# A change to a kernel

A Trainium2 kernel in raw Bass. Each change is traced through the code before it is run; then its result is given, and at the end why.

## The inputs

From the reference program:

~~~python
D_MODEL = 1024
BATCH = 1
SEQ = 512
DEPTH = 1
DEC_BATCH = 8
DEC_SEQ = 4
PAST_LEN = 512
PAGE_SIZE = 128
MIX_WIDTH = D_MODEL
HG_HEADS = 4
HG_DIM = (MIX_WIDTH // 2) // HG_HEADS
HG_WIDTH = HG_HEADS * HG_DIM
HG_CHUNK = 32
MB_HEADS = 8
MB_DIM = (MIX_WIDTH - HG_WIDTH) // MB_HEADS
MB_WIDTH = MB_HEADS * MB_DIM
MB_BLOCK = 256
MB_TOPK = 3
MB_QBLK = 64
IN_WIDTHS = (HG_WIDTH, HG_WIDTH, HG_WIDTH, HG_WIDTH, MB_WIDTH, MB_WIDTH, MB_WIDTH)
IN_PROJ = sum(IN_WIDTHS)
MEM_LEN = 256
XA_HEADS = 4
XA_DIM = D_MODEL // XA_HEADS
N_GROUPS = 4
EXP_PER_GROUP = 8
N_EXPERTS = N_GROUPS * EXP_PER_GROUP
EXP_TOPK = 2
D_EXPERT = D_MODEL
MOE_BLK = 128
RMS_EPS = 1e-6
kernel_name = 'hymba_hgrn2_moba_hmoe_step'
~~~

The reference program's inputs, by name, type and shape:

~~~text
x_prompt: float32 [1, 512, 1024]
x_sample: float32 [8, 4, 1024]
state_hgrn: float32 [1, 8, 4, 128, 128]
cache_moba_k: float32 [1, 40, 128, 8, 64]
cache_moba_v: float32 [1, 40, 128, 8, 64]
cache_mem_k: float32 [1, 8, 256, 4, 256]
cache_mem_v: float32 [1, 8, 256, 4, 256]
page_table: int32 [8, 4]
mem_prompt: float32 [1, 256, 1024]
g_mix: float32 [1, 1024]
w_in: float32 [1, 1024, 3584]
hg_lb: float32 [2, 512]
hg_norm: float32 [1, 128]
w_out: float32 [1, 1024, 1024]
g_cross: float32 [1, 1024]
g_mem: float32 [1, 1024]
w_xq: float32 [1, 1024, 1024]
w_xk: float32 [1, 1024, 1024]
w_xv: float32 [1, 1024, 1024]
w_xo: float32 [1, 1024, 1024]
g_ffn: float32 [1, 1024]
w_grp: float32 [1, 1024, 4]
b_grp: float32 [1, 4]
w_exp: float32 [1, 1024, 32]
b_exp: float32 [1, 32]
w1: float32 [1, 32, 1024, 1024]
w3: float32 [1, 32, 1024, 1024]
w2: float32 [1, 32, 1024, 1024]
g_final: float32 [1024]
~~~

## The kernel

This version passes the check below. Parts that the changes do not touch are left out, as marked.

~~~python
from contextlib import ExitStack
import numpy as np
import concourse.bass as bass
from concourse import mybir
F32 = mybir.dt.float32
U32 = mybir.dt.uint32
I32 = mybir.dt.int32
ACT = mybir.ActivationFunctionType
ALU = mybir.AluOpType
AX = mybir.AxisListType.X
P = 128
D = 1024
KC = D // P
SEQ = 512
NT = SEQ // P
NB, NQ = 8, 4
NS = NB * NQ
TOK = SEQ + NS
TILES = [(i, P) for i in range(NT)] + [(NT, NS)]
HG, HD = 4, 128
# ... lines 21 to 23 left out
PAGE, NPG, NPHYS = 128, 4, 40
PAST = NPG * PAGE
XH, XD, MEM = 4, 256, 256
MT = MEM // P
# ... lines 28 to 72 left out
OUTS = [("y_prompt", (1, SEQ, D)), ("y_sample", (NB, NQ, D)), ("hg_prompt", (1, 1, HG, HD, HD)),
        ("mk_prompt", (1, 1, SEQ, MB, MD)), ("mv_prompt", (1, 1, SEQ, MB, MD)),
        ("xk_prompt", (1, 1, MEM, XH, XD)), ("xv_prompt", (1, 1, MEM, XH, XD)),
# ... lines 76 to 86 stand in the diff
    def add(eng, *name):
        jobs.append((name, eng))
    def turned(what, tiles):
        for i, _ in tiles:
            add("A", what, i, 0)
            add("V", what, i, 1)
    def all_of(eng, what, numbers=range(5)):
        for n in numbers:
            add(eng, what, n)
# ... lines 96 to 120 stand in the diff
        if h < MB:
# ... lines 122 to 165 left out
    def summed(what, turn, samples):
        for i, _ in TILES:
            add("V", what, 0, i)
# ... lines 169 to 187 stand in the diff
        for c in range(5):
# ... lines 189 to 216 left out
class Banks:
# ... lines 218 to 227 left out
        self.filled = sem("psum_filled")
        self.emptied = {"A": sem("act_emptied"), "V": sem("dve_emptied")}
    def bank(self, *name):
        return self.psum[self.number[name] % RING]
    def wait_filled(self, eng, *name):
        eng.wait_ge(self.filled, self.number[name] + 1)
    def wait_emptied(self, eng, *name):
        who = self.jobs[self.number[name]][1]
        eng.wait_ge(self.emptied[who], self.rank[name] + 1)
# ... lines 237 to 242 left out
    def empties(self, ins, *name):
        ins.then_inc(self.emptied[self.jobs[self.number[name]][1]], 1)
class Steps:
    def __init__(self, sem):
        self.sem, self.n = sem, 0
# ... lines 248 to 253 left out
def step_kernel(nc, a):
    with ExitStack() as ctx:
        def sb(name, shape, dt=F32):
            return ctx.enter_context(nc.sbuf_tensor(name, shape, dt))
        def sem(name):
            return ctx.enter_context(nc.semaphore(name))
        ring = sb("ring", [P, 12, 2, D])
        r_x = sb("r_x", [P, 5 * D])
        r_h = sb("r_h", [P, KC * TOK])
        r_mix = sb("r_mix", [P, KC * TOK])
        r_c = sb("r_c", [P, 16 * TOK])
        gain = sb("gain", [P, D])
        ident = sb("ident", [P, P])
# ... lines 267 to 275 left out
        before = sb("before", [P, P])
# ... lines 277 to 299 left out
        tok_rows = nc.dram_tensor("tok_rows", [TOK, D], F32, kind="Internal").ap()
        out_rows = nc.dram_tensor("out_rows", [NBLK * CAP, D], F32, kind="Internal").ap()
        def part(buf, at, *shape):
            n = int(np.prod(shape))
            v = buf[:, at:at + n]
            if len(shape) == 1:
                return v
            names = "abcd"[:len(shape)]
            kw = {c: s for c, s in zip(names[1:], shape[1:])}
            return v.rearrange(f"p ({' '.join(names)}) -> p {' '.join(names)}", **kw)
        flat = ring[:, :, :, :].rearrange("p a b n -> p (a b n)")
        W0, KV, TAIL = 0, 8192, 16384
        wslot = [part(flat, W0 + 4096 * n, KC, 512) for n in range(2)]
        xr = part(r_x, 0, 5, D)
        hT = part(r_h, 0, KC, TOK)
        mixT = part(r_mix, 0, KC, TOK)
        hn = [part(r_c, D * n, D) for n in range(2)]
        qh = part(r_c, 0, HG, TOK)
        fk = part(r_c, 4 * TOK, HG, TOK)
        mqT = part(r_c, 8 * TOK, 4, TOK)
        mkT = part(r_c, 12 * TOK, 4, TOK)
        vh = part(flat, TAIL, 5, 512)
        gh = part(flat, TAIL + 2560, 5, 512)
        mv = part(flat, TAIL + 5120, NT, 512)
        kds = part(flat, TAIL + 7168, 512)
        mkn = part(r_mix, 0, 5, 512)
# ... lines 326 to 340 left out
        s0 = part(r_h, 0, NB, HG, HD)
        kdx = part(r_x, 0, NB, 512)
# ... lines 343 to 349 stand in the diff
        ptS = part(r_c, TOK, NPG, P)
        ptn = part(r_c, TOK + 512, P)
# ... lines 352 to 357 left out
        memkT = part(flat, TAIL + 6144, KC, MEM)
        qT = part(r_c, 0, KC, TOK)
# ... lines 360 to 366 stand in the diff
        xptS = part(r_mix, MEM, MT, P)
# ... lines 368 to 390 left out
        J = Banks(nc, psum, sem)
        x_in = [sem(f"x{i}_in") for i in range(5)]
        gain0_in, gain_in = sem("gain0_in"), sem("gain_in")
        const_in = sem("const_in")
        page_in = sem("pages_in")
# ... lines 396 to 404 stand in the diff
        rooted = sem("rooted")
        normed = sem("normed")
# ... lines 407 to 413 left out
        qx_done = sem("qx_done")
# ... lines 415 to 421 left out
        out_mk, out_mv, out_s, out_mem, out_s0 = (sem(f"out_{n}") for n in ("mk", "mv", "s", "mem", "s0"))
        rows_out = [sem(f"rows{n}_out") for n in range(2)]
# ... lines 424 to 438 left out
        CONSTS = [(ident, "c_ident"), (maskd, "c_maskd"), (masko, "c_masko"), (masks, "c_masks"),
# ... lines 440 to 447 left out
        def rows(i):
            return P if i < NT else NS
        def tok(i):
            return slice(P * i, P * i + rows(i))
# ... lines 452 to 462 stand in the diff
            return w_moe[m][e][256 * q:256 * (q + 1), :].rearrange("(a p) n -> p a n", p=P)
        def load_pages(eng, dst, pool_name, b, s):
            for j in range(NPG):
                page = eng.value_load(a["page_table"][b:b + 1, j:j + 1], min_val=0, max_val=NPHYS - 1)
                src = a[pool_name][0][bass.ds(page, 1)].rearrange("a r h d -> (a r) (h d)")
                eng.dma_start(dst[:, j, :], src).then_inc(s, 16)
        @block.sync
        def _(sp):
            for i in range(NT):
                sp.dma_start(xr[:, i, :], x_rows[:, i, :]).then_inc(x_in[i], 16)
                if i == 0:
                    sp.dma_start(gain[:, :], a["g_mix"].to_broadcast([P, D])).then_inc(gain0_in, 16)
            sp.dma_start(xr[0:NS, NT, :], x_samp).then_inc(x_in[NT], 16)
            def weights(tag):
                n = WPOS[tag]
                name, col, _ = WBLOCKS[n]
                if n >= 2:
                    J.wait_filled(sp, *last[WBLOCKS[n - 2][2]])
                src = a[name][0].rearrange("(k p) n -> p k n", p=P)[:, :, 512 * col:512 * (col + 1)]
                sp.dma_start(wslot[n % 2], src).then_inc(w_in[n % 2], 16)
            def value_pages(g):
                for b in range(4 * g, 4 * g + 4):
                    load_pages(sp, vbuf[b % 4], "cache_moba_v", b, v_in)
            def mem_values(g):
# ... lines 487 to 499 stand in the diff
            for tag in ("xq0", "xq1", "xo0", "xo1"):
                weights(tag)
            J.wait_filled(sp, "XOs", 0, 1)
            mem_values(1)
            J.wait_filled(sp, "XOs", 1, 1)
# ... lines 505 to 511 stand in the diff
            with sp.Fori(1, NE) as e:
                for r in range(12):
                    sp.wait_ge(w_used, 12 * e + (r - 11))
                    sp.dma_start(ring[:, r, :, :], moe_chunk(r, e)).then_inc(wm_in[r], 16)
            sp.wait_ge(routed, 1)
            n_ov = sp.value_load(ovi[0:1, 0:1], min_val=0, max_val=XBLK)
            with sp.If(n_ov > 0):
                with sp.Fori(0, XBLK // 2) as j:
                    with sp.If(2 * j < n_ov):
                        for u in range(2):
                            ex = sp.value_load(ovi[0:1, bass.ds(2 * j + (u + 1), 1)], min_val=0, max_val=NE - 1)
                            for r in range(12):
                                sp.wait_ge(w_used, 24 * j + (12 * (NE + u) + r - 11))
                                sp.dma_start(ring[:, r, :, :], moe_chunk(r, ex)).then_inc(wm_in[r], 16)
            for i, r in TILES:
                sp.wait_ge(normed, 18 + i)
                sp.dma_start(y_rows[:, i, :] if i < NT else y_samp, yg[i][0][0:r, :]).then_inc(fin_out, 16)
# ... lines 529 to 535 stand in the diff
            pool.dma_start(lbl[:, :, :], a["hg_lb"].rearrange("l (h k) -> k l h", k=HD),
                           allow_slow_non_contiguous=True).then_inc(const_in, 16)
            pool.dma_start(ghn[:, :], a["hg_norm"].to_broadcast([P, HD])).then_inc(const_in, 16)
# ... lines 539 to 541 left out
            pool.dma_start(out_rows[NE * CAP:, :].rearrange("(p r) (c d) -> p (r c) d", p=P, d=P),
                           zeros[:, :].unsqueeze(1).to_broadcast([P, n, P])).then_inc(zeros_out, 16)
            pool.wait_ge(normed, 5)
            pool.memset(part(r_x, 0, 2048), 0.0).then_inc(zeroed, 1)
            pool.memset(part(flat, KV + 7 * TOK + 3 * P, 3 * SEQ), 0.0).then_inc(zeroed, 1)
# ... lines 547 to 552 left out
            J.wait_filled(pool, "hgT", NT)
# ... lines 554 to 579 stand in the diff
            pool.dma_start(wr[:, :, NG:36], a["w_exp"][0].rearrange("(k p) n -> p k n", p=P)).then_inc(rtw_in, 16)
            pool.dma_start(rt["bias"][:, 0:NG], a["b_grp"].to_broadcast([P, NG])).then_inc(rtw_in, 16)
            pool.dma_start(rt["bias"][:, NG:36], a["b_exp"].to_broadcast([P, NE])).then_inc(rtw_in, 16)
            pool.wait_ge(normed, 17)
            pool.dma_start(gain[:, :], a["g_final"].to_broadcast([P, D])).then_inc(gain_in, 16)
            pool.wait_ge(routed, 1)
            pool.wait_ge(rows_out[0], 48)
            pool.wait_ge(rows_out[1], 32)
# ... lines 588 to 607 left out
        def _(act):
# ... lines 609 to 615 left out
            def norm_root(n, src):
                r = src.shape[0]
                rstd_root(n, src, D, hn[n % 2][0:r, :])
            def evac(out, *name, view=None):
                J.wait_filled(act, *name)
                src = J.bank(*name)
# ... lines 622 to 634 stand in the diff
                s = J.bank("hf", c)
# ... lines 636 to 641 left out
            for c in range(5):
                J.wait_filled(act, "hq", c)
                if c >= 2:
                    J.wait_emptied(act, "hq", c - 2)
                n = SEQ if c < 4 else 128
# ... lines 647 to 655 stand in the diff
                act.activation(hgt["tb"], hgt["ta"], ACT.Exp).then_inc(hga, 1)
# ... lines 657 to 661 left out
                act.activation(hgt["dec"], hgt["dec"], ACT.Exp).then_inc(hga, 1)
# ... lines 663 to 683 stand in the diff
                s = J.bank("mq", c)
                if c < 4:
                    ins = act.activation(mqT[:, c, 0:SEQ], s, ACT.Copy, scale=MD ** -0.5)
                else:
# ... lines 688 to 695 stand in the diff
                else:
# ... lines 697 to 711 stand in the diff
                    ins = act.activation(gh[:, i, :], J.bank("hg", i), ACT.Exp, scale=-1.0)
                else:
                    for n in range(4):
# ... lines 715 to 720 stand in the diff
                evac(kds[0:NS, HD * h:HD * (h + 1)], "kds", h, view=lambda s: s[0:NS, 0:HD])
# ... lines 722 to 732 left out
            def turn_heads(i):
                evac(mixT[:, 0:HG, tok(i)], "hgT", i,
                     view=lambda s: s.rearrange("p (h t) -> p h t", h=HG)[:, :, 0:rows(i)])
# ... lines 736 to 770 left out
            for n in range(4):
                dst = (memk, memv)[n // 2]
# ... lines 773 to 808 left out
# ... lines 809 to 824 stand in the diff
# ... lines 825 to 877 left out
# ... lines 878 to 896 stand in the diff
            act.activation(rt["ex"], rt["ex"], ACT.Exp).then_inc(r_exp, 1)
            def pair(j):
                first = isinstance(j, int)
                act.wait_ge(xt_full, j + 1)
                act.activation(xT[:, 4:8, :], psum[1].rearrange("p (k t) -> p k t", k=4), ACT.Copy).then_inc(xt_free, 1)
# ... lines 902 to 938 left out
        def _(dve):
            st = Steps(v_step)
            def v(ins):
                st.did(ins)
                st.settle(dve)
            def evac(out, *name, view=None):
                J.wait_filled(dve, *name)
                src = J.bank(*name)
                J.empties(dve.tensor_copy(out, view(src) if view else src), *name)
# ... lines 948 to 955 left out
            def norm_scale(n, src, out):
                r = src.shape[0]
                dve.wait_ge(rooted, n + 1)
# ... lines 959 to 968 stand in the diff
# ... lines 969 to 982 left out
# ... lines 983 to 995 stand in the diff
# ... lines 996 to 1016 left out
                st.did(dve.tensor_tensor(cut(t["dec"], CH, 0, SEQ), b32[:, :, CH - 1:CH].to_broadcast([P, NCH, CH]),
                                         b32, ALU.subtract))
# ... lines 1019 to 1024 stand in the diff
# ... lines 1025 to 1034 left out
            def weights_inside(h):
                J.wait_filled(dve, "attd", h)
                J.empties(dve.copy_predicated(att[:, h, :], maskd[:, :].bitcast(U32), J.bank("attd", h)), "attd", h)
                J.wait_filled(dve, "atto", h)
                J.wait_emptied(dve, "attd", h)
                s = J.bank("atto", h)
                a4 = att[:, h, :].rearrange("p (c j u) -> p j c u", j=CH // SUB, u=SUB)
                for j in range(3):
                    st.did(dve.copy_predicated(a4[:, j + 1], masko[:, P * j:P * (j + 1)].bitcast(U32)
                                               .rearrange("p (c u) -> p c u", u=SUB),
                                               s[:, P * j:P * (j + 1)].rearrange("p (c u) -> p c u", u=SUB)))
                J.empties(dve.copy_predicated(atts[0:NS, NS * h:NS * (h + 1)],
                                              masks[:, 0:NS].bitcast(U32), s[0:NS, 3 * P:3 * P + NS]), "atto", h)
            def gated(i):
# ... lines 1049 to 1054 left out
                    ins = dve.tensor_tensor(g, J.bank("hg", i)[0:r, :], g, ALU.mult)
# ... lines 1056 to 1058 left out
                        ins = dve.tensor_tensor(g[:, c], J.bank("hg", i)[NS * n:NS * (n + 1), 0:P], g[:, c], ALU.mult)
                J.empties(ins, "hg", i)
# ... lines 1061 to 1073 stand in the diff
                    J.wait_filled(dve, "o", (n - 5) // 4)
                if n:
                    J.wait_emptied(dve, "U", n - 1)
                for h in range(HG):
                    u = J.bank("U", n)[:, HD * h:HD * (h + 1)]
                    dst = state[:, (n + 1) % 6, h, :]
# ... lines 1080 to 1206 left out
            def add_rows(tag, half, i):
# ... lines 1208 to 1211 left out
                else:
                    for n in range(4):
# ... lines 1214 to 1243 stand in the diff
            dve.wait_ge(gain_in, 32)
# ... lines 1245 to 1311 left out
            mem_keys_turned(7)
# ... lines 1313 to 1320 stand in the diff
                J.wait_filled(dve, "logit", i)
                J.empties(dve.tensor_tensor(lg[0:r, i, :], rt["bias"][0:r, :], J.bank("logit", i)[0:r, 0:36], ALU.add),
                          "logit", i)
            dve.wait_ge(gain_in, 48)
# ... lines 1325 to 1328 left out
            J.wait_emptied(dve, "logit", NT)
# ... lines 1330 to 1473 left out
        def _(pe):
            def turn(what, i, n, ready):
                r = rows(i)
                pe.wait_ge(normed, ready)
                for half in range(2):
                    J.wait_free(pe, what, i, half)
                    s = J.bank(what, i, half)
                    for k in range(4):
                        ins = pe.transpose(s[:, P * k:P * k + r], hn[n % 2][0:r, P * (4 * half + k):P * (4 * half + k + 1)],
                                           ident[0:r, 0:r])
                    J.fills(ins, what, i, half)
            def weights(tag):
                n = WPOS[tag]
                pe.wait_ge(w_in[n % 2], 16 * (n // 2 + 1))
                return wslot[n % 2]
# ... lines 1489 to 1494 left out
            def features_out(what, *key, chunks=range(5)):
                w = weights(what if not key else f"xq{key[0]}")
                for c in chunks:
                    if c == 0:
                        J.wait_free(pe, what, *key, "rows")
                        J.fills(quarters(J.bank(what, *key, "rows"), NT, w, hT), what, *key, "rows")
                    J.wait_free(pe, what, *key, c)
                    s = J.bank(what, *key, c)
                    if c < 4:
                        for k in range(KC):
                            ins = pe.matmul(s, w[:, k, P * c:P * (c + 1)], hT[:, k, 0:SEQ], start=(k == 0), stop=(k == KC - 1))
                    else:
                        J.wait_emptied(pe, what, *key, "rows")
                        ins = pe.transpose(s[:, 0:P], srows[:, :], ident[:, :])
                    J.fills(ins, what, *key, c)
            def rows_of(name, i, w, lhs):
                J.wait_free(pe, *name)
                if i == NT:
                    J.fills(quarters(J.bank(*name), i, w, lhs), *name)
                    return
                for k in range(KC):
                    ins = pe.matmul(J.bank(*name), lhs[:, k, tok(i)], w[:, k, :], start=(k == 0), stop=(k == KC - 1))
                J.fills(ins, *name)
            def weights_inside(h):
# ... lines 1519 to 1526 left out
                for j in range(3):
                    for i in range(NT):
                        c = slice(P * j + NS * i, P * j + NS * (i + 1))
                        pe.matmul(s[:, c], kb[j][:, tok(i)], hgt["qo"][:, c], start=True, stop=True)
# ... lines 1531 to 1548 stand in the diff
                s = J.bank("mkT", c)
                for n in range(4):
                    if c < 4:
                        ins = pe.transpose(s[:, P * n:P * (n + 1)], mkn[:, n, P * c:P * (c + 1)], ident[:, :])
# ... lines 1553 to 1571 stand in the diff
                for i in range(NT):
# ... lines 1573 to 1664 left out
            for n in range(4):
# ... lines 1666 to 1671 left out
                if n == 1:
                    for c in range(4):
# ... lines 1674 to 1676 left out
                        for m in range(4):
                            k, i = 2 * c + m // 2, m % 2
# ... lines 1679 to 1689 stand in the diff
                if b0 == 4:
                    pe.wait_ge(sc_free, 1)
                J.wait_emptied(pe, "KT", b0 + 1, 2)
                J.wait_emptied(pe, "KT", b0 + 1, 3)
# ... lines 1694 to 1752 left out
            sample_out(1)
# ... lines 1754 to 1774 stand in the diff
            summed("x1", "o", mixT, "h2T", 7, lambda: out_turned(1), ("OsT", 1))
            J.wait_emptied(pe, "h2T", NT, 0)
            J.wait_emptied(pe, "h2T", NT, 1)
            for half in range(2):
                features_out("xq", half)
            for c in range(5):
                J.wait_emptied(pe, "xq", 1, c)
            J.wait_emptied(pe, "memKT", 2)
            J.wait_emptied(pe, "memKT", 3)
            for h in range(XH + 1):
# ... lines 1785 to 1792 left out
                if h:
# ... lines 1794 to 1801 left out
                    for c in range(2):
                        J.wait_free(pe, "XOT", g, c)
                        for k in range(MT):
                            ins = pe.matmul(J.bank("XOT", g, c), memv[:, k, P * (2 * g + c):P * (2 * g + c + 1)], xpt[g % 2][:, k, :],
# ... lines 1806 to 1817 stand in the diff
# ... lines 1818 to 1820 left out
                J.wait_emptied(pe, "XKT", b0 + 1, 2)
                J.wait_emptied(pe, "XKT", b0 + 1, 3)
# ... lines 1823 to 1868 left out
# ... lines 1869 to 1876 stand in the diff
                J.wait_emptied(pe, "h3T", i, 1)
                for k in range(KC):
                    ins = pe.matmul(J.bank("logit", i)[0:rows(i), 0:36], hT[:, k, tok(i)], wr[:, k, :], start=(k == 0), stop=(k == KC - 1))
                J.fills(ins, "logit", i)
# ... lines 1881 to 1973 left out
~~~

## The check

Each version is built for the chip and then run in the instruction-level simulator with its race detector on. The run must end, and the outputs must be finite and agree with the reference within bounds. A version can fail by a data race, a semaphore race, a deadlock, NaN or inf, wrong values, a read of memory that it has not written, or a refusal by the build. The simulator fills memory that was never written with NaN and refuses most reads of bytes that still belong to an earlier tile. The race detector takes semaphore waits and drains, with what follows from them, as order. Queue order serves between TensorE's matmuls and transposes, except in the row-tile case below; on another engine it does not order a compute instruction's write after an earlier compute instruction's read, whatever the distance. It also counts as data races, when nothing orders them, two engines on one PSUM bank and 32-partition quadrant, reads included; two matmuls from different row tiles of one tiling mode into one bank and quadrant; and two Pool instructions in which different Q7 cores both read or both write the same 16 partitions, the cores being counted from each operand's start partition. A wait on an engine's compute instruction covers its earlier compute instructions. Most reads of SBUF or PSUM bytes last written under another tensor's name are refused, padding included.

## Change 1, to the kernel above

~~~diff
--- before.py
+++ after.py
@@ -76,11 +76,12 @@
         ("hg_sample", (1, NB, HG, HD, HD)), ("mk_sample", (1, NB, NQ, MB, MD)),
         ("mv_sample", (1, NB, NQ, MB, MD))]
 IN = {"hq": 0, "hf": 1, "hi": 2, "hg": 3, "mq": 4, "mk": 5, "mv": 6}
-WBLOCKS = [("w_in", IN[n], n) for n in ("hf", "hq", "mk", "mq", "mv", "hi", "hg")] + \
+WBLOCKS = [("w_in", IN[n], n) for n in ("mk", "hf", "hq", "mq", "mv", "hi", "hg")] + \
           [("w_xk", 0, "xk0"), ("w_xk", 1, "xk1"), ("w_xv", 0, "xv0"), ("w_xv", 1, "xv1"),
            ("w_out", 0, "o0"), ("w_out", 1, "o1"), ("w_xq", 0, "xq0"), ("w_xq", 1, "xq1"),
            ("w_xo", 0, "xo0"), ("w_xo", 1, "xo1")]
 WPOS = {n: i for i, (_, _, n) in enumerate(WBLOCKS)}
+LAST_HALF = [NT] + list(range(NT))
 RING = 6
 def plan_jobs():
     jobs = []
@@ -96,25 +97,26 @@
     def weights_inside(h):
         add("V", "attd", h)
         add("V", "atto", h)
-    turned("hT", TILES)
+    for i, _ in TILES:
+        turned("hT", TILES[i:i + 1])
+        if i:
+            add("A", "mk", i - 1)
+    add("A", "mk", NT)
     add("A", "hf", "rows")
     all_of("A", "hf")
     add("A", "hq", "rows")
     all_of("V", "hq")
-    all_of("A", "mk")
     add("A", "mq", "rows")
-    all_of("A", "mq", [0])
+    all_of("A", "mq")
+    all_of("A", "mkT")
     weights_inside(0)
-    all_of("A", "mq", [1, 2, 3, 4])
-    all_of("A", "mkT")
+    all_of("A", "mv")
     weights_inside(1)
-    all_of("A", "mv")
-    all_of("A", "hi", [0])
+    all_of("A", "hi")
     weights_inside(2)
-    all_of("A", "hi", [1, 2, 3, 4])
-    all_of("V", "hg", [0])
+    all_of("V", "hg", [0, 1, 2])
     weights_inside(3)
-    all_of("V", "hg", [1, 2, 3, 4])
+    all_of("V", "hg", [3, 4])
     all_of("A", "kdn", range(HG))
     all_of("A", "kds", range(HG))
     def moba_step(h):
@@ -169,19 +171,19 @@
             if i == 0:
                 for name in samples:
                     add("V", *name)
-        for i, _ in TILES:
+        for n, i in enumerate(LAST_HALF):
             add("V", what, 1, i)
-            if i >= 2:
-                turned(turn, TILES[i - 2:i - 1])
-            if what == "x2" and i == NT:
-                add("V", "logit", 0)
-                add("V", "logit", 1)
-        for i in (NT - 1, NT):
-            turned(turn, TILES[i:i + 1])
-            if what == "x2":
-                add("V", "logit", i - 1)
-        if what == "x2":
-            add("V", "logit", NT)
+            if n >= 2:
+                turned(turn, [(LAST_HALF[n - 2], 0)])
+        logit = [("logit", i) for i in LAST_HALF] if what == "x2" else []
+        for name in logit[:2]:
+            add("V", *name)
+        for n in (NT - 1, NT):
+            turned(turn, [(LAST_HALF[n], 0)])
+            for name in logit[n - 1:n]:
+                add("V", *name)
+        for name in logit[NT:]:
+            add("V", *name)
     summed("x1", "h2T", [("OsT", 1)])
     for half in range(2):
         add("A", "xq", half, "rows")
@@ -343,7 +345,7 @@
         qx = part(r_x, 4096, HG, NB * NS)
         pb = [[part(flat, KV + 512 * (4 * n + i), SEQ) for i in range(NT)] for n in range(2)]
         pt = [part(flat, KV + 4096 + 2048 * n, NT, SEQ) for n in range(2)]
-        kbuf = [part(r_x, 2048 * n, NPG, 512) for n in range(2)]
+        kbuf = [part(r_x, 0, NPG, 512), part(r_x, 2048, NPG, 512), part(r_c, 8 * TOK, NPG, 512)]
         vbuf = [part(flat, KV + 2048 * n, NPG, 512) for n in range(4)]
         kT = [part(r_h, 2048 * n, 4, PAST) for n in range(2)]
         sx = part(r_c, 0, PAST + NS)
@@ -360,7 +362,7 @@
         oT = part(r_c, 8 * TOK, KC, TOK)
         xp = [part(r_mix, 1024 * n, NT, MEM) for n in range(2)]
         xpt = [part(r_mix, 2048 + 1024 * n, MT, SEQ) for n in range(2)]
-        xkbuf = [part(flat, TAIL + 2048 * n, MT, D) for n in range(2)]
+        xkbuf = [part(flat, TAIL + 2048 * n, MT, D) for n in range(3)]
         xvbuf = [part(flat, KV + 2048 * n, MT, D) for n in range(4)]
         xkT = [part(r_h, 2048 * n, KC, MEM) for n in range(2)]
         xsx = part(r_mix, 0, MEM)
@@ -396,9 +398,9 @@
         w_in = [sem(f"wslot{n}_in") for n in range(2)]
         mem_in = sem("mem_in")
         s0_in = sem("s0_in")
-        k_in = [sem(f"k{n}_in") for n in range(2)]
+        k_in = [sem(f"k{n}_in") for n in range(3)]
         v_in = sem("v_in")
-        xk_in = [sem(f"xk{n}_in") for n in range(2)]
+        xk_in = [sem(f"xk{n}_in") for n in range(3)]
         xv_in = sem("xv_in")
         xr_in = sem("xr_in")
         rtw_in = sem("router_weights_in")
@@ -452,11 +454,11 @@
         last = {"hf": ("hf", 4), "hq": ("hq", 4), "mk": ("mk", 4), "mq": ("mq", 4), "mv": ("mv", 4),
                 "hi": ("hi", 4), "hg": ("hg", 4)}
         for n in range(2):
-            last[f"o{n}"] = ("x1", n, 4)
+            last[f"o{n}"] = ("x1", n, (NT, LAST_HALF[-1])[n])
             last[f"xk{n}"] = ("mem", n, 1)
             last[f"xv{n}"] = ("mem", 2 + n, 1)
             last[f"xq{n}"] = ("xq", n, 4)
-            last[f"xo{n}"] = ("x2", n, 4)
+            last[f"xo{n}"] = ("x2", n, (NT, LAST_HALF[-1])[n])
         w_moe = [a["w1"][0], a["w3"][0], a["w2"][0]]
         def moe_chunk(r, e):
             m, q = (r % 2, r // 2) if r < 8 else (2, r - 8)
@@ -487,13 +489,25 @@
                 for b in range(4 * g, 4 * g + 4):
                     sp.dma_start(xvbuf[b % 4], a["cache_mem_v"][0][b].rearrange("(m p) h d -> p m (h d)", p=P))\
                         .then_inc(xv_in, 16)
-            for tag in ("hf", "hq", "mk", "mq", "mv", "hi", "hg", "xk0", "xk1"):
+            def key_pages(b):
+                load_pages(sp, kbuf[b % 3], "cache_moba_k", b, k_in[b % 3])
+            for tag in ("mk", "hf", "hq", "mq", "mv", "hi", "hg", "xk0", "xk1"):
                 weights(tag)
             J.wait_filled(sp, "OT", 3)
             value_pages(0)
+            J.wait_emptied(sp, "Us", NB - 1)
+            key_pages(0)
+            key_pages(1)
+            sp.wait_ge(qx_done, 1)
+            key_pages(2)
             for tag in ("xv0", "xv1", "o0", "o1"):
                 weights(tag)
+            for b in range(3, 7):
+                J.wait_filled(sp, "KT", b - 3, 3)
+                key_pages(b)
             J.wait_filled(sp, "Os", 0)
+            J.wait_filled(sp, "KT", 4, 3)
+            key_pages(7)
             value_pages(1)
             J.wait_filled(sp, "Os", 1)
             mem_values(0)
@@ -505,7 +519,7 @@
             for r in range(4, 12):
                 sp.dma_start(ring[:, r, :, :], moe_chunk(r, 0)).then_inc(wm_in[r], 16)
             for half in range(2):
-                J.wait_filled(sp, "x2", half, NT)
+                J.wait_filled(sp, *last[f"xo{half}"])
                 slot = WPOS[f"xo{half}"] % 2
                 for r in (2 * slot, 2 * slot + 1):
                     sp.dma_start(ring[:, r, :, :], moe_chunk(r, 0)).then_inc(wm_in[r], 16)
@@ -529,7 +543,9 @@
             sp.wait_ge(fin_out, 80)
         @block.gpsimd
         def _(pool):
-            for buf, name in CONSTS[:8] + CONSTS[8:]:
+            for n, (buf, name) in enumerate(CONSTS):
+                if n == 1:
+                    pool.wait_ge(x_in[NT], 16)
                 full = buf[:, :] if len(buf.shape) == 2 else buf[:, :, :].rearrange("p a b -> p (a b)")
                 q = page_in if name == "c_ident" else const_in
                 pool.dma_start(full, a[name]).then_inc(q, 16)
@@ -554,26 +570,22 @@
             pool.dma_start(gain[:, :], a["g_mem"].to_broadcast([P, D])).then_inc(gain_in, 16)
             J.wait_emptied(pool, "Us", NB - 1)
             pool.dma_start(a["hg_sample"][0].rearrange("b h k v -> k b h v"), s0).then_inc(out_s0, 16)
-            for b in range(2):
-                load_pages(pool, kbuf[b], "cache_moba_k", b, k_in[b])
             pool.wait_ge(normed, 7)
             pool.dma_start(gain[:, :], a["g_cross"].to_broadcast([P, D])).then_inc(gain_in, 16)
-            for b in range(2, NB):
-                J.wait_filled(pool, "KT", b - 2, 3)
-                load_pages(pool, kbuf[b % 2], "cache_moba_k", b, k_in[b % 2])
             J.wait_filled(pool, "KT", NB - 1, 3)
             pool.dma_start(xr[:, 0:NT, :], x_rows).then_inc(xr_in, 16)
             pool.dma_start(xr[0:NS, NT, :], x_samp).then_inc(xr_in, 16)
             J.wait_filled(pool, "mem", 3, 1)
             pool.wait_ge(out_mem, 32)
             for b in range(NB):
-                if b >= 2:
-                    if b == 2:
-                        pool.wait_ge(normed, 12)
-                        pool.dma_start(gain[:, :], a["g_ffn"].to_broadcast([P, D])).then_inc(gain_in, 16)
-                    J.wait_filled(pool, "XKT", b - 2, 3)
-                pool.dma_start(xkbuf[b % 2], a["cache_mem_k"][0][b].rearrange("(m p) h d -> p m (h d)", p=P))\
-                    .then_inc(xk_in[b % 2], 16)
+                if b == 2:
+                    pool.wait_ge(normed, 12)
+                    pool.dma_start(gain[:, :], a["g_ffn"].to_broadcast([P, D])).then_inc(gain_in, 16)
+                    J.wait_filled(pool, "XOT", XH - 1, 1)
+                if b >= 3:
+                    J.wait_filled(pool, "XKT", b - 3, 3)
+                pool.dma_start(xkbuf[b % 3], a["cache_mem_k"][0][b].rearrange("(m p) h d -> p m (h d)", p=P))\
+                    .then_inc(xk_in[b % 3], 16)
             J.wait_filled(pool, "XOsT", 1, 1)
             wr = rt["wr"].rearrange("p (k n) -> p k n", k=KC)
             pool.dma_start(wr[:, :, 0:NG], a["w_grp"][0].rearrange("(k p) n -> p k n", p=P)).then_inc(rtw_in, 16)
@@ -622,13 +634,32 @@
                 J.empties(act.activation(out, view(src) if view else src, ACT.Copy), *name)
             def sample_rows(*what):
                 evac(srows[:, :], *what, "rows", view=lambda s: s[:, 0:P])
+            def turned(what, i):
+                evac(hT[:, 0:4, tok(i)], what, i, 0,
+                     view=lambda s: s.rearrange("p (k t) -> p k t", k=4)[:, :, 0:rows(i)])
+            def rows_evac(dst, what, i):
+                if i < NT:
+                    evac(dst, what, i)
+                    return
+                J.wait_filled(act, what, i)
+                for n in range(4):
+                    ins = act.activation(dst[0:NS, P * n:P * (n + 1)], J.bank(what, i)[NS * n:NS * (n + 1), 0:P], ACT.Copy)
+                J.empties(ins, what, i)
             for i, r in TILES:
                 act.wait_ge(x_in[i], 16)
                 if i >= 2:
                     J.wait_filled(act, "hT", i - 2, 1)
                 norm_root(i, xr[0:r, i, :])
-                evac(hT[:, 0:4, tok(i)], "hT", i, 0,
-                     view=lambda s, r=r: s.rearrange("p (k t) -> p k t", k=4)[:, :, 0:r])
+                if i:
+                    turned("hT", i - 1)
+                if i >= 2:
+                    rows_evac(mkn[:, i - 2, :], "mk", i - 2)
+            turned("hT", NT)
+            for i in (NT - 1, NT):
+                rows_evac(mkn[:, i, :], "mk", i)
+            J.wait_emptied(act, "mk", NT)
+            act.dma_start(a["mk_prompt"][0, 0].rearrange("(i p) h d -> p i (h d)", p=P), mkn[:, 0:NT, :]).then_inc(out_mk, 16)
+            act.dma_start(a["mk_sample"][0].rearrange("b t h d -> (b t) (h d)"), mkn[0:NS, NT, :]).then_inc(out_mk, 16)
             sample_rows("hf")
             for c in range(5):
                 J.wait_filled(act, "hf", c)
@@ -647,9 +678,10 @@
                 act.activation(qtmp[c % 2][:, 0:n], J.bank("hq", c)[:, 0:n], ACT.Exp, scale=-1.0).then_inc(exped, 1)
             act.wait_ge(hgd, 1)
             act.activation(lb[:, :], lb[:, :], ACT.Exp).then_inc(hga, 1)
-            def head_exps(h):
+            def head_log(h):
                 act.wait_ge(hgd, 2 * h + 2)
                 act.activation(hgt["lf"], fk[:, h, :], ACT.Ln).then_inc(hga, 1)
+            def head_exps(h):
                 act.wait_ge(hgd, 2 * h + 3)
                 b3 = hgt["b"][:, 0:SEQ].rearrange("p (c t) -> p c t", t=CH)
                 bs = hgt["b"][:, SEQ:TOK].rearrange("p (c t) -> p c t", t=NQ)
@@ -663,21 +695,6 @@
                 act.activation(dl[:, h, 0:NCH], b3[:, :, CH - 1], ACT.Exp).then_inc(hga, 1)
                 act.activation(dl[:, h, NCH:NCH + NB], bs[:, :, NQ - 1], ACT.Exp).then_inc(hga, 1)
                 act.activation(hgt["lf"], hgt["b"], ACT.Exp).then_inc(hga, 1)
-            def rows_evac(dst, what, i):
-                if i < NT:
-                    evac(dst, what, i)
-                    return
-                J.wait_filled(act, what, i)
-                for n in range(4):
-                    ins = act.activation(dst[0:NS, P * n:P * (n + 1)], J.bank(what, i)[NS * n:NS * (n + 1), 0:P], ACT.Copy)
-                J.empties(ins, what, i)
-            for i, r in TILES:
-                rows_evac(mkn[:, i, :], "mk", i)
-                if i == 1:
-                    head_exps(0)
-            J.wait_emptied(act, "mk", NT)
-            act.dma_start(a["mk_prompt"][0, 0].rearrange("(i p) h d -> p i (h d)", p=P), mkn[:, 0:NT, :]).then_inc(out_mk, 16)
-            act.dma_start(a["mk_sample"][0].rearrange("b t h d -> (b t) (h d)"), mkn[0:NS, NT, :]).then_inc(out_mk, 16)
             sample_rows("mq")
             for c in range(5):
                 J.wait_filled(act, "mq", c)
@@ -688,8 +705,10 @@
                     ins = act.activation(mqT[:, :, SEQ:TOK], s[:, 0:128].rearrange("p (c t) -> p c t", c=4),
                                          ACT.Copy, scale=MD ** -0.5)
                 J.empties(ins, "mq", c)
+                if c == 1:
+                    head_log(0)
                 if c == 2:
-                    head_exps(1)
+                    head_exps(0)
             for c in range(5):
                 if c < 4:
                     evac(mkT[:, c, 0:SEQ], "mkT", c)
@@ -697,15 +716,19 @@
                     evac(mkT[:, :, SEQ:TOK], "mkT", c, view=lambda s: s[:, 0:128].rearrange("p (c t) -> p c t", c=4))
             for i, r in TILES:
                 rows_evac(mv[:, i, :] if i < NT else mvs, "mv", i)
+                if i == 0:
+                    head_log(1)
                 if i == 1:
-                    head_exps(2)
+                    head_exps(1)
             J.wait_emptied(act, "mv", NT)
             act.dma_start(a["mv_prompt"][0, 0].rearrange("(i p) h d -> p i (h d)", p=P), mv).then_inc(out_mv, 16)
             act.dma_start(a["mv_sample"][0].rearrange("b t h d -> (b t) (h d)"), mvs[:, :]).then_inc(out_mv, 16)
             for i, r in TILES:
                 rows_evac(vh[:, i, :], "hi", i)
-                if i == 2:
-                    head_exps(3)
+                if i == 0:
+                    head_log(2)
+                if i == 1:
+                    head_exps(2)
             for i, r in TILES:
                 J.wait_filled(act, "hg", i)
                 if i < NT:
@@ -715,6 +738,10 @@
                         ins = act.activation(gh[0:NS, i, P * n:P * (n + 1)], J.bank("hg", i)[NS * n:NS * (n + 1), 0:P],
                                              ACT.Exp, scale=-1.0)
                 ins.then_inc(exped, 1)
+                if i == 0:
+                    head_log(3)
+                if i == 1:
+                    head_exps(3)
             for h in range(HG):
                 evac(kdn[:, :, h, :], "kdn", h, view=lambda s: s.rearrange("p (i k) -> p i k", i=NT))
             for h in range(HG):
@@ -809,16 +836,13 @@
             sample_exps(1)
             sample_probs(1)
             sample_out(1)
-            def turned(what, i):
-                evac(hT[:, 0:4, tok(i)], what, i, 0,
-                     view=lambda s: s.rearrange("p (k t) -> p k t", k=4)[:, :, 0:rows(i)])
-            for i, r in TILES:
-                if i >= 2:
-                    turned("h2T", i - 2)
-                    J.wait_filled(act, "h2T", i - 2, 1)
+            for n, i in enumerate(LAST_HALF):
+                if n >= 2:
+                    turned("h2T", LAST_HALF[n - 2])
+                    J.wait_filled(act, "h2T", LAST_HALF[n - 2], 1)
                 J.wait_emptied(act, "x1", 1, i)
-                norm_root(7 + i, xr[0:r, i, :])
-            for i in range(3, 5):
+                norm_root(7 + n, xr[0:rows(i), i, :])
+            for i in LAST_HALF[3:]:
                 turned("h2T", i)
             def scaled_q(half, c):
                 J.wait_filled(act, "xq", half, c)
@@ -878,19 +902,20 @@
             mem_exps(1)
             mem_probs(1)
             mem_out(1)
-            def stored_and_turned(i):
-                act.wait_ge(normed, 13 + i)
-                act.dma_start(tok_rows[P * i:P * i + rows(i), :], hn[i % 2][0:rows(i), :]).then_inc(rows_out[i % 2], 16)
+            def stored_and_turned(n):
+                i = LAST_HALF[n]
+                act.wait_ge(normed, 13 + n)
+                act.dma_start(tok_rows[P * i:P * i + rows(i), :], hn[n % 2][0:rows(i), :]).then_inc(rows_out[n % 2], 16)
                 turned("h3T", i)
-            for i, r in TILES:
-                if i >= 2:
-                    stored_and_turned(i - 2)
-                    J.wait_filled(act, "h3T", i - 2, 1)
-                    act.wait_ge(rows_out[i % 2], 16 * (i // 2))
+            for n, i in enumerate(LAST_HALF):
+                if n >= 2:
+                    stored_and_turned(n - 2)
+                    J.wait_filled(act, "h3T", LAST_HALF[n - 2], 1)
+                    act.wait_ge(rows_out[n % 2], 16 * (n // 2))
                 J.wait_emptied(act, "x2", 1, i)
-                norm_root(12 + i, xr[0:r, i, :])
-            for i in range(3, 5):
-                stored_and_turned(i)
+                norm_root(12 + n, xr[0:rows(i), i, :])
+            for n in range(3, 5):
+                stored_and_turned(n)
             act.wait_ge(r_exp_in, 1)
             act.activation(rt["ge"], rt["ge"], ACT.Exp).then_inc(r_exp, 1)
             act.wait_ge(r_exp_in, 2)
@@ -959,10 +984,15 @@
                 y = refined(y0[0:r, n:n + 1], ss[0:r, n:n + 1], D, [nt[0:r, k, n:n + 1] for k in range(3)], 1)
                 dve.scalar_tensor_tensor(out=out, in0=src, scalar=y, in1=gain[0:r, :], op0=ALU.mult, op1=ALU.mult)\
                     .then_inc(normed, 1)
+            def turned(what, i):
+                evac(hT[:, 4:8, tok(i)], what, i, 1,
+                     view=lambda s: s.rearrange("p (k t) -> p k t", k=4)[:, :, 0:rows(i)])
             dve.wait_ge(gain0_in, 16)
             for i, r in TILES:
                 norm_scale(i, xr[0:r, i, :], hn[i % 2][0:r, :])
-                evac(hT[:, 4:8, tok(i)], "hT", i, 1, view=lambda s, r=r: s.rearrange("p (k t) -> p k t", k=4)[:, :, 0:r])
+                if i:
+                    turned("hT", i - 1)
+            turned("hT", NT)
             dve.wait_ge(const_in, NCONST)
             dve.tensor_tensor(lb[:, :], lbl[:, 1, :], lbl[:, 0, :], ALU.subtract).then_inc(hgd, 1)
             for c in range(5):
@@ -983,13 +1013,13 @@
             v(dve.reciprocal(lb[:, :], lb[:, :]))
             v(dve.tensor_scalar(omlb[:, :], lb[:, :], -1.0, 1.0, ALU.mult, ALU.add))
             J.wait_emptied(dve, "hf", 4)
-            allf = fk.rearrange("p h t -> p (h t)")
-            v(dve.tensor_scalar(allf, allf, 1.0, None, ALU.add))
-            v(dve.reciprocal(allf, allf))
             dve.wait_ge(zeroed, 3)
             t = hgt
             def cut(x, size, lo, hi):
                 return x[:, lo:hi].rearrange("p (c t) -> p c t", t=size)
+            def gate_share(h):
+                v(dve.tensor_scalar(fk[:, h, :], fk[:, h, :], 1.0, None, ALU.add))
+                v(dve.reciprocal(fk[:, h, :], fk[:, h, :]))
             def decayed(h):
                 f = fk[:, h, :]
                 dve.tensor_scalar(f, f, omlb[:, h:h + 1], lb[:, h:h + 1], ALU.mult, ALU.add).then_inc(hgd, 1)
@@ -1019,6 +1049,8 @@
                 bs = cut(t["b"], NQ, SEQ, TOK)
                 dve.tensor_tensor(cut(t["dec"], NQ, SEQ, TOK), bs[:, :, NQ - 1:NQ].to_broadcast([P, NB, NQ]),
                                   bs, ALU.subtract).then_inc(hgd, 1)
+                if h == HG - 1:
+                    gated(0)
                 q, k = qh[:, h, :], fk[:, h, :]
                 dve.wait_ge(hga, 11 * h + 12)
                 st.did(dve.tensor_tensor(t["qd"], q, t["tb"], ALU.mult))
@@ -1061,13 +1093,17 @@
                 J.wait_emptied(dve, "hg", i)
                 g3 = g.rearrange("p (h v) -> p h v", h=HG)
                 st.did(dve.tensor_tensor(g3, g3, ghn[0:r, :].unsqueeze(1).to_broadcast([r, HG, HD]), ALU.mult))
+            gate_share(0)
             for h in range(HG):
                 decayed(h)
-                if h == HG - 1:
-                    gated(0)
+                if h < HG - 1:
+                    gate_share(h + 1)
+                else:
+                    gated(1)
+                    gated(2)
                 weights_inside(h)
-            for i in range(1, 5):
-                gated(i)
+            gated(3)
+            gated(4)
             def new_state(n):
                 J.wait_filled(dve, "U", n)
                 if n >= 5:
@@ -1214,30 +1250,28 @@
                         c = slice(P * n, P * (n + 1))
                         ins = dve.tensor_tensor(x[:, c], x[:, c], J.bank(tag, half, i)[NS * n:NS * (n + 1), 0:P], ALU.add)
                 J.empties(ins, tag, half, i)
-            def summed(what, turned, n0, meanwhile, logit=None):
-                def norm(i):
-                    norm_scale(n0 + i, xr[0:rows(i), i, :], hn[(n0 + i) % 2][0:rows(i), :])
-                def turn(i):
-                    evac(hT[:, 4:8, tok(i)], turned, i, 1,
-                         view=lambda s: s.rearrange("p (k t) -> p k t", k=4)[:, :, 0:rows(i)])
+            def summed(what, turn, n0, meanwhile, logit=None):
+                def norm(n):
+                    i = LAST_HALF[n]
+                    norm_scale(n0 + n, xr[0:rows(i), i, :], hn[(n0 + n) % 2][0:rows(i), :])
                 for i, _ in TILES:
                     add_rows(what, 0, i)
                     if i == 0:
                         meanwhile()
-                for i, _ in TILES:
+                for n, i in enumerate(LAST_HALF):
                     add_rows(what, 1, i)
-                    if i:
-                        norm(i - 1)
-                    if i >= 2:
-                        turn(i - 2)
+                    if n:
+                        norm(n - 1)
+                    if n >= 2:
+                        turned(turn, LAST_HALF[n - 2])
                 norm(NT)
                 if logit:
                     logit(0)
                     logit(1)
-                for i in (NT - 1, NT):
-                    turn(i)
+                for n in (NT - 1, NT):
+                    turned(turn, LAST_HALF[n])
                     if logit:
-                        logit(i - 1)
+                        logit(n - 1)
                 if logit:
                     logit(NT)
             dve.wait_ge(xr_in, 32)
@@ -1313,8 +1347,9 @@
             mem_probs(1)
             mem_out(1)
             lg = rt["lg"].rearrange("p (i n) -> p i n", n=36)
-            def logit(i):
-                if i == 0:
+            def logit(n):
+                i = LAST_HALF[n]
+                if n == 0:
                     dve.wait_ge(rtw_in, 64)
                     v(dve.memset(lg, 0.0))
                 r = rows(i)
@@ -1531,18 +1566,21 @@
                 ins = pe.matmul(s[0:NS, 3 * P:3 * P + NS], hgt["kd"][:, SEQ:TOK], hgt["qd"][:, SEQ:TOK], start=True, stop=True)
                 J.fills(ins, "atto", h)
             pe.wait_ge(page_in, 16)
+            w = wslot[WPOS["mk"] % 2]
+            def key_rows(i):
+                J.wait_emptied(pe, "hT", i, 0)
+                J.wait_emptied(pe, "hT", i, 1)
+                if i == 0:
+                    weights("mk")
+                rows_of(("mk", i), i, w, hT)
             for i, r in TILES:
                 turn("hT", i, i, i + 1)
-            J.wait_emptied(pe, "hT", NT, 0)
-            J.wait_emptied(pe, "hT", NT, 1)
+                if i:
+                    key_rows(i - 1)
+            key_rows(NT)
             features_out("hf")
             features_out("hq")
-            w = weights("mk")
-            for i, r in TILES:
-                rows_of(("mk", i), i, w, hT)
-            features_out("mq", chunks=[0])
-            weights_inside(0)
-            features_out("mq", chunks=[1, 2, 3, 4])
+            features_out("mq")
             J.wait_emptied(pe, "mk", NT)
             for c in range(5):
                 J.wait_free(pe, "mkT", c)
@@ -1553,19 +1591,19 @@
                     else:
                         ins = pe.transpose(s[:, NS * n:NS * (n + 1)], mkn[0:NS, NT, P * n:P * (n + 1)], ident[0:NS, 0:NS])
                 J.fills(ins, "mkT", c)
-            weights_inside(1)
+            weights_inside(0)
             w = weights("mv")
             for i, r in TILES:
                 rows_of(("mv", i), i, w, hT)
+            weights_inside(1)
             w = weights("hi")
-            rows_of(("hi", 0), 0, w, hT)
+            for i, r in TILES:
+                rows_of(("hi", i), i, w, hT)
             weights_inside(2)
-            for i in range(1, 5):
-                rows_of(("hi", i), i, w, hT)
             w = weights("hg")
-            rows_of(("hg", 0), 0, w, hT)
-            weights_inside(3)
-            for i in range(1, 5):
+            for i, r in TILES:
+                if i == 3:
+                    weights_inside(3)
                 rows_of(("hg", i), i, w, hT)
             for h in range(HG):
                 J.wait_free(pe, "kdn", h)
@@ -1679,11 +1717,11 @@
                             ins = pe.transpose(J.bank("memKT", c)[:, P * m:P * (m + 1)], memk[:, i, P * k:P * (k + 1)], ident[:, :])
                         J.fills(ins, "memKT", c)
             def keys_turned(b):
-                pe.wait_ge(k_in[b % 2], 16 * NPG * (b // 2 + 1))
+                pe.wait_ge(k_in[b % 3], 16 * NPG * (b // 3 + 1))
                 for c in range(4):
                     J.wait_free(pe, "KT", b, c)
                     for j in range(NPG):
-                        ins = pe.transpose(J.bank("KT", b, c)[:, P * j:P * (j + 1)], kbuf[b % 2][:, j, P * c:P * (c + 1)],
+                        ins = pe.transpose(J.bank("KT", b, c)[:, P * j:P * (j + 1)], kbuf[b % 3][:, j, P * c:P * (c + 1)],
                                            ident[:, :])
                     J.fills(ins, "KT", b, c)
             def scores(b0):
@@ -1754,21 +1792,21 @@
             def summed(what, wtag, lhs, turned, n0, meanwhile, samples, logit=None):
                 for half in range(2):
                     w = weights(f"{wtag}{half}")
-                    for i, r in TILES:
+                    for n, i in enumerate(LAST_HALF if half else range(NT + 1)):
                         if i == NT and half == 0:
                             J.wait_emptied(pe, *samples)
                         rows_of((what, half, i), i, w, lhs)
                         if i == 0 and half == 0:
                             meanwhile()
-                        if half and i >= 2:
-                            turn(turned, i - 2, n0 + i - 2, n0 + i - 1)
+                        if half and n >= 2:
+                            turn(turned, LAST_HALF[n - 2], n0 + n - 2, n0 + n - 1)
                 if logit:
                     logit(0)
                     logit(1)
-                for i in range(NT - 1, NT + 1):
-                    turn(turned, i, n0 + i, n0 + i + 1)
+                for n in (NT - 1, NT):
+                    turn(turned, LAST_HALF[n], n0 + n, n0 + n + 1)
                     if logit:
-                        logit(i - 1)
+                        logit(n - 1)
                 if logit:
                     logit(NT)
             J.wait_emptied(pe, "OsT", 0)
@@ -1806,12 +1844,12 @@
                                             start=(k == 0), stop=(k == MT - 1))
                         J.fills(ins, "XOT", g, c)
             def mem_keys_turned(b):
-                pe.wait_ge(xk_in[b % 2], 16 * (b // 2 + 1))
+                pe.wait_ge(xk_in[b % 3], 16 * (b // 3 + 1))
                 for c in range(4):
                     J.wait_free(pe, "XKT", b, c)
                     for n in range(4):
                         k, i = 2 * c + n // 2, n % 2
-                        ins = pe.transpose(J.bank("XKT", b, c)[:, P * n:P * (n + 1)], xkbuf[b % 2][:, i, P * k:P * (k + 1)], ident[:, :])
+                        ins = pe.transpose(J.bank("XKT", b, c)[:, P * n:P * (n + 1)], xkbuf[b % 3][:, i, P * k:P * (k + 1)], ident[:, :])
                     J.fills(ins, "XKT", b, c)
             def mem_scores(b0):
                 if b0 == 0:
@@ -1869,8 +1907,9 @@
             mem_probs_turned(1)
             mem_out(1)
             wr = rt["wr"].rearrange("p (k n) -> p k n", k=KC)
-            def logit(i):
-                if i == 0:
+            def logit(n):
+                i = LAST_HALF[n]
+                if n == 0:
                     pe.wait_ge(rtw_in, 64)
                 J.wait_free(pe, "logit", i)
                 J.wait_emptied(pe, "h3T", i, 0)
~~~

### Trace

**Step 1. The hunks in order.**
- `WBLOCKS` puts "mk" first. `LAST_HALF` is [4,0,1,2,3].
- The job plan interleaves "mk" with "hT", regroups "mq", "mkT", "mv", "hi", "hg", and emits half 1, the turns and the logits in `LAST_HALF` order.
- A third `kbuf` lies in r_c at 8*TOK and a third `xkbuf` in the ring at TAIL+4096. `k_in` and `xk_in` become three semaphores each.
- `last` for o0, o1, xo0, xo1 is renamed. SP loads key pages, and its expert loads wait on `last`.
- Pool loads ident first and the other constants after `x_in[NT]`; it loses the key pages and rotates `xkbuf` by 3.
- ACT: `turned`, early "mk" evacuation, `head_log` split from `head_exps`, half-1 norms in the new order.
- DVE: `turned`, `gate_share`, moved `gated`, `summed` and `logit` in the new order.
- PE: `key_rows`, regrouped heads, modulo-3 buffers, `summed` and `logit` in the new order.

**Step 2. Weight slots.** mk is n=0 (slot 0), hf n=1 (slot 1), hq n=2 (slot 0), mq n=3 (slot 1). PE's `weights` waits `16 * (n // 2 + 1)`: mk 16 on slot 0, hf 16 on slot 1, hq 32 on slot 0. SP loads hq only after `last["mk"]` = ("mk", 4) is filled. Both sides use WPOS, so the slots agree.

**Step 3. First norm with "mk".** PE order is hT0, hT1, mk0, hT2, mk1, hT3, mk2, hT4, mk3, mk4. The plan gives the same order, with numbers 0,1 | 2,3 | 4 | 5,6 | 7 | 8,9 | 10 | 11,12 | 13 | 14. ACT empties hT0, hT1, mk0, hT2, mk1, hT3, mk2, hT4, mk3, mk4, so the ranks match.

Can it lock? ACT at i=2 waits for hT(0,1) filled, which needs normed 1, which of ACT's roots needs only root 0. `key_rows(0)` needs both hT0 halves emptied: ACT does its half after root 1, DVE after scale 1. Neither needs mk0. Rewriting hn[0] at root 2 follows hT(0,1) filled. `key_rows(NT)` waits for the last hT halves before "hf" reads hT. No cycle appears. Whether another buffer in use at that time shares the early part of r_mix with `mkn` stands in left-out lines.

**Step 4. Heads.** `hgd` takes 1, then two per head; `head_log(h)` waits 2h+2 and `head_exps(h)` 2h+3, each in ACT order. For h=3, DVE increments `hgd` to 9 and then runs `gated(0)`. ACT did the exp of hg 0 before `head_log(3)`, so that wait is met. `head_exps(3)` follows hg 1, which PE fills before `weights_inside(3)`. DVE then takes hg 1, hg 2, attd 3, atto 3, hg 3, hg 4, as planned. With attd 0 as number k, hg 2 is k+18 and reuses the bank of k+12, which is hi 3; ACT empties it before "hg". `gate_share` works on one head's slice of `fk`, through settled operations, before that head's `decayed`. This part closes.

**Step 5. Key pages.** kbuf[2] is r_c 4352 to 6400, inside `mqT` (4352 to 6528). SP waits for "OT" 3 filled and then `qx_done` before `key_pages(2)`; the producer of `qx_done` is left out. Page b=3 goes to kbuf[0] after KT(0,3) filled, and its PE wait is 16*4*2 = 128 on k_in[0]. That increment cannot mix with the wait for 64, which PE passed before KT 0. b=7 waits for KT(4,3) and reuses kbuf[1]. The counts hold.

**Step 6. Memory keys.** xkbuf[2] ends at TAIL+6144, where `memkT` begins. Is something live there? Pool waits for ("XOT", 3, 1) at b=2, the last printed PE read of `memv`; that is the order needed if `memv` lies there, whose place is left out. b=3 waits for XKT(0,3). SP refills ring rows 8 to 11 after "XOs" 1,1. Nothing printed breaks this.

**Step 7. Half 1 of "x1".** PE fills x1(1,4), x1(1,0), x1(1,1), then turns tile 4 with hn index 7 and ready 8; then x1(1,2), turn 0 (ready 9); x1(1,3), turn 1 (ready 10); then turn 2 (11) and turn 3 (12). ACT roots 7+n for `LAST_HALF[n]` and DVE scales likewise. The plan adds the same order. `last["o1"]` is ("x1", 1, 3), the true last read of that slot. So the sum itself is consistent, and tile 4 is now the first one turned and tile 3 the last.

**Step 8. Who waits for the turned tiles?** After `summed("x1", ...)` the unchanged PE lines are `J.wait_emptied(pe, "h2T", NT, 0)` and `J.wait_emptied(pe, "h2T", NT, 1)`, then `features_out("xq", half)`. `wait_emptied` waits for `self.rank[name] + 1`, the rank of tile 4. Formerly that rank was the highest of the h2T jobs; now it is the lowest. The wait covers tile 4 only, not the later evacuations.

Do other waits cover them? Let ("xq",0,"rows") be number m. Before it stand h2T(3,1) m-1, (3,0) m-2, (2,1) m-3, (2,0) m-4, (1,1) m-5, (1,0) m-6. The body of `wait_free` is left out, but six banks call for the emptying of the job six back. So the rows job brings (1,0), and chunk 0, number m+1, brings (1,1). Chunk 0 then runs `pe.matmul(s, w[:, k, P * c:P * (c + 1)], hT[:, k, 0:SEQ], ...)`, reading columns 0 to 511, tiles 2 and 3 included. Turn 3's wait for normed 12 covers DVE only up to its scale of tile 3, which precedes `turned(turn, LAST_HALF[3])`. The `w_in` wait follows SP and x1 fills, not these copies.

So ACT's write of hT[:, 0:4, 256:512] and DVE's write of hT[:, 4:8, 256:512] for tiles 2 and 3 are unordered with PE's read. Engines synchronise only through semaphores, as the Trainium skill's big-picture page states, so this is a race in SBUF.

**Step 9. The same pattern at the router.** DVE still has `J.wait_emptied(dve, "logit", NT)`, while `logit(4)` now writes tile 3 last. That wait covers the first logit only. The Trainium skill's VectorE page says that AWS's compiler treats a same-engine read after write as needing a semaphore. The reads that follow are left out, so this is a likely second race unless a left-out line orders them.

**Step 10. The remaining places.** `stored_and_turned(n)` uses hn[n%2], index 12+n of equal parity; rows_out[0] gets 3*16 = 48 and rows_out[1] gets 32, as Pool waits. PE's `logit(n)` waits for h3T of its own tile, and for n=4 that is tile 3. These close.

**Step 11. Weighing.** The certain fault is step 8: the stale wait for tile NT lets the "xq" matmuls read hT while tiles 2 and 3 are still being written, with no ordering on any schedule. It comes before the router's stale wait. No deadlock or refusal was found earlier. The forecast is a data race on hT between PE and the ACT and DVE evacuations.

Verdict before the run: it fails with a data race (chance of passing: 4 in 100).

### Result

The version failed with a data race.

~~~text
RaceCondition: Single-core race (core 0)
READ(r_h) without proper synchronization with prior op WRITE(r_h) which is Activation instruction #276, but this READ is only synchronized with Activation instructions through #275.
Prior Instruction I-2315 : ACT Activation wait:S[psum_filled]>=246 out=[dt.float32@r_h_set+256:[[4352, 128], [544, 4], [1, 128]]] in=[dt.float32@psum_set+2560:[[4096, 128], [1, 512]], 0, 1, 0] func=ActivationFunctionType.Copy  update:S[act_emptied]++1
Current Instruction I-6513 :  PE Matmult wait:S[dve_emptied]>=127 out=[dt.float32@psum_set+2048:[[4096, 128], [1, 512]]] in=[dt.float32@r_h_set:[[4352, 128], [1, 512]], dt.float32@ring_set+4096:[[24576, 128], [1, 128]]] start_tensor_calc=True stop_tensor_calc=False tile_size=(128, 128) tile_position=(0, 0) 
~~~

## Trying a fix

Step 8 found this fault. With m = 249, the write I-2315 waits for `psum_filled` 246 and is h2T(2,0); the read I-6513 is xq chunk 0, number 250, whose `dve_emptied` 127 brings h2T(1,1). Both stale NT waits must name `LAST_HALF[-1]`; step 9's on "logit" is renamed with them.

~~~diff
--- before.py
+++ after.py
@@ -1362,5 +1362,5 @@
             iota3 = lambda n: iota[:, 0:n].unsqueeze(1).to_broadcast([P, 5, n])
             v(dve.memset(R["g8"], -3e38))
-            J.wait_emptied(dve, "logit", NT)
+            J.wait_emptied(dve, "logit", LAST_HALF[-1])
             g8 = R["g8"].rearrange("p (i n) -> p i n", n=8)
             m8 = R["m8"].rearrange("p (i n) -> p i n", n=8)
@@ -1812,6 +1812,6 @@
             J.wait_emptied(pe, "OsT", 0)
             summed("x1", "o", mixT, "h2T", 7, lambda: out_turned(1), ("OsT", 1))
-            J.wait_emptied(pe, "h2T", NT, 0)
-            J.wait_emptied(pe, "h2T", NT, 1)
+            J.wait_emptied(pe, "h2T", LAST_HALF[-1], 0)
+            J.wait_emptied(pe, "h2T", LAST_HALF[-1], 1)
             for half in range(2):
                 features_out("xq", half)
~~~

Tile 3 holds the highest h2T rank on ACT and on DVE, so the two waits cover every slice of hT before "xq". The logit wait then covers all five tiles. No count changes and every awaited job precedes its wait, so no deadlock is added. The remaining risk lies behind the first race: `xkbuf[2]` against left-out buffers, and left-out lines that still take NT for the last tile. A pass is likely. Chance of passing: 83 in 100.

The patched version passed the check.

The pass confirms that the h2T waits cure the race; the version was not run on a chip. The "rows" job of "xq" reads tile 4 alone and now waits for tile 3 too, an overlap given up. For "logit" the rename is not shown to be needed: no message named that wait. That `dve_emptied` 127 stands for h2T(1,1) rests on the left-out `wait_free`, though six banks fit it.

## Why change 1 failed

The deciding rule is the check's: a wait on an engine's compute instruction covers that instruction and its earlier compute instructions, not later ones. Before the change tile NT was turned last, so its rank covered every earlier h2T evacuation on both engines. A chip could be harmed too: the Trainium skill's big-picture page says that engines synchronise only through semaphores, so PE could read stale columns (not run).

The trace in hindsight. The forecast was right, and step 8 decided it. Its guess about the left-out `wait_free` body agrees with `dve_emptied>=127`. "Through #275" very likely reaches past h2T(1,0) to the root of tile 3, which turn 3's wait for normed 12 covers by way of DVE's wait on `rooted`.

Step 9's premise is right: the old wait covered the first logit only. Its "likely second race" was not shown by any run. Left-out lines may hold other order for those reads.

The pass settles, for the checker, the doubts of steps 3, 5 and 6 about early r_mix, the `qx_done` producer and the place of `memv`, which rested on left-out lines.

To carry over. When a change reorders the jobs on an evacuating engine, revisit each unchanged wait that names one job as the last: it must name the job now emptied last, or later evacuations stay unordered with the reader unless something else orders them.
